# A change to a kernel

A Trainium2 kernel in raw Bass. Each change is traced through the code before it is run; then its result is given, and at the end why.

## The inputs

From the reference program:

~~~python
D_MODEL = 1024
BATCH = 1
SEQ = 1024
DEPTH = 2
MIX_WIDTH = D_MODEL
GROUP_WIDTH = MIX_WIDTH // 4
SSD_HEAD_DIM = 64
SSD_HEADS = GROUP_WIDTH // SSD_HEAD_DIM
SSD_N_GROUPS = 2
SSD_STATE = 128
SSD_CONV = 4
SSD_CHUNK = 128
SSD_XBC = GROUP_WIDTH + 2 * SSD_N_GROUPS * SSD_STATE
RET_HEAD_DIM = 64
RET_HEADS = GROUP_WIDTH // RET_HEAD_DIM
RET_CHUNK = 128
ROPE_BASE = 10000.0
LRU_BLOCKS = 4
LRU_BLOCK_DIM = GROUP_WIDTH // LRU_BLOCKS
LRU_CONV = 4
LRU_C = 8.0
GLA_HEADS = 4
GLA_VAL_DIM = GROUP_WIDTH // GLA_HEADS
GLA_KEY_DIM = GLA_VAL_DIM // 2
GLA_GATE_RANK = 16
GLA_GATE_NORM = 16.0
GLA_CHUNK = 64
D_FF = -(-8 * D_MODEL // (3 * 256)) * 256
DEEPNORM_ALPHA = (2 * DEPTH) ** 0.25
DEEPNORM_BETA = (8 * DEPTH) ** -0.25
EPS = 1e-5
IN_WIDTH = sum(IN_SPLITS)
kernel_name = 'hybrid_ssd_retnet_rglru_gla_deepnorm_adaln'
~~~

The reference program's inputs, by name, type and shape:

~~~text
x: float32 [1, 1024, 1024]
c: float32 [1, 1024]
positions: int32 [1, 1024]
w_ada: float32 [2, 1024, 6144]
b_ada: float32 [2, 6144]
w_in: float32 [2, 1024, 3348]
ssd_conv_w: float32 [2, 4, 768]
ssd_conv_b: float32 [2, 768]
ssd_dt_bias: float32 [2, 4]
ssd_a_log: float32 [2, 4]
ssd_d: float32 [2, 4]
ssd_norm_w: float32 [2, 256]
ret_norm_w: float32 [2, 256]
lru_conv_w: float32 [2, 4, 256]
lru_conv_b: float32 [2, 256]
lru_wa: float32 [2, 4, 64, 64]
lru_ba: float32 [2, 256]
lru_wx: float32 [2, 4, 64, 64]
lru_bx: float32 [2, 256]
lru_lambda: float32 [2, 256]
gla_wg2: float32 [2, 16, 128]
gla_bg: float32 [2, 128]
gla_norm_w: float32 [2, 256]
w_out: float32 [2, 1024, 1024]
ln1_w: float32 [2, 1024]
ln1_b: float32 [2, 1024]
ffn_w_up: float32 [2, 1024, 5632]
ffn_w_down: float32 [2, 2816, 1024]
ln2_w: float32 [2, 1024]
ln2_b: float32 [2, 1024]
~~~

## The kernel

This version passes the check below. Parts that the changes do not touch are left out, as marked.

~~~python
import math
from contextlib import ExitStack
import numpy as np
import concourse.bass as bass
import concourse.mybir as mybir
F32 = mybir.dt.float32
F32R = mybir.dt.float32r
I32 = mybir.dt.int32
ALU = mybir.AluOpType
ACT = mybir.ActivationFunctionType
P = 128
D = 1024
T = 1024
DEPTH = 2
KD = D // P
HALF = 512
# ... lines 17 to 20 left out
D_FF = 2816
NF = D_FF // P
PART = 6
# ... lines 24 to 30 left out
IN_SEGMENTS = [(COL_Z, 8), (COL_RET, 8), (COL_GLA_QKV, 4), (COL_GLA_R, 2), (COL_LRU_X, 2), (COL_LRU_GATE, 2)]
N_IN = sum(n for _, n in IN_SEGMENTS)
FULL_PARTS = NF // PART
LAST_PART = NF - FULL_PARTS * PART
N_TILES = N_IN + KD + 2 * NF + (FULL_PARTS + 1) * KD
ADA_PAIRS = 24
ROWS = {}
_n = 0
# ... lines 39 to 42 left out
    ROWS[_name] = (_n, _count)
    _n += _count
N_ROWS = _n
CONST = {}
_n = 0
# ... lines 48 to 146 left out
_n = 0
for _step in ORDER:
    UNIT[_step] = _n
    _n += UNITS_OF.get(_step[0], 0)
UNIT_OUT = _n
MISC = {}
_n = 0
# ... lines 154 to 168 stand in the diff
        self.sem = ctx.enter_context(nc.semaphore(name))
        self.name, self.layer, self.before, self.step = name, layer, before, step
        self.counted = 0
        Signal.all.append(self)
    def inc(self, instruction, times=1):
        self.counted += times
        instruction.then_inc(self.sem, self.step)
    def at(self, l, n):
        return l * (self.layer * self.step) + n * self.step + self.before * self.step
def build(nc, a, out):
    Signal.all = []
    ctx = ExitStack()
    with ctx:
        KB = 1024
# ... lines 183 to 188 left out
        def place(name, shape, dt=F32, at=None):
            if at is None:
                at = region(4 * int(np.prod(shape[1:])))
            return nc.alloc_sbuf_tensor_at(name, shape, dt, offset=at)
        op_hi = place("op_hi", [P, KD, T], F32R)
        op_lo = place("op_lo", [P, KD, T], F32R)
        ada_first = nc.alloc_sbuf_tensor_at("ada_first", [P, KD, 2 * D], F32, offset=place_at[0] - 64 * KB)
        w_raw = [place(f"w_raw{i}", [P, KD, P]) for i in range(2)]
        w_hi = [place(f"w_hi{i}", [P, KD, P], F32R) for i in range(2)]
        w_lo = [place(f"w_lo{i}", [P, KD, P], F32R) for i in range(2)]
        ada_raw = [place(f"ada_raw{i}", [P, 4, 256]) for i in range(2)]
        ada_sum = [place(f"ada_sum{i}", [P, 256]) for i in range(2)]
        X = region(32 * KB)
        Y = region(48 * KB)
        TMP = region(16 * KB)
        ax = place("ax", [P, KD, T], at=X)
        act_hi = place("act_hi", [P, PART, T], F32R, at=Y)
        act_lo = place("act_lo", [P, PART, T], F32R, at=Y + 24 * KB)
# ... lines 207 to 214 left out
        tmp = place("tmp", [P, 8, HALF], at=TMP)
# ... lines 216 to 226 left out
        par = place("par", [P, N_ROWS])
        par_rows = place("par_rows", [N_ROWS, P])
        b_ada = place("b_ada_columns", [P, DEPTH, 48])
# ... lines 230 to 235 stand in the diff
        lru_w = place("lru_w", [P, 2, 2, P])
        gate_w = place("gate_w", [16, P])
# ... lines 238 to 240 left out
        stat = place("stat", [P, 4, 32])
        te = place("te", [P, 8])
        ring = [ctx.enter_context(nc.psum_tensor(f"ring{i}", [P, HALF], F32)) for i in range(4)]
        core = [ctx.enter_context(nc.psum_tensor(f"core{i}", [P, HALF], F32)) for i in range(4)]
        residual = nc.dram_tensor("residual", (KD, P, T), F32, kind="Internal").ap()
        rotary = nc.dram_tensor("rotary", (2, P, T), F32, kind="Internal").ap()
        def signal(name, layer, before=0, step=1):
            return Signal(ctx, nc, name, layer, before, step)
# ... lines 249 to 257 left out
        split_done = signal("split_done", N_TILES)
        half_done = signal("half_done", N_TILES)
        tile_done = signal("tile_done", N_TILES, 2)
# ... lines 261 to 270 left out
        residual_loaded = signal("residual_loaded", 1, 0, 16)
        rotary_saved = signal("rotary_saved", 0, 1, 16)
# ... lines 273 to 280 stand in the diff
        conv_tanh = signal("conv_tanh", 6)
        small_copied = signal("small_copied", 2)
# ... lines 283 to 297 left out
        ln_dev = signal("ln_dev", 4)
        up_tanh = signal("up_tanh", 2 * NF)
        up_hi = signal("up_hi", 2 * NF)
        c_copied = signal("c_copied", 0, 1)
# ... lines 302 to 308 stand in the diff
        gla_final = signal("gla_final", 4)
        par_ready = signal("par_ready", 1)
# ... lines 311 to 333 left out
        sums_made = signal("sums_made", 32)
        ln_var = signal("ln_var", 4)
        ln_rstd = signal("ln_rstd", 4)
        ln_norm = signal("ln_norm", 32)
        up_act = signal("up_act", 2 * NF)
        up_lo = signal("up_lo", 2 * NF, 2)
        c_ready = signal("c_ready", 0, 1)
        mod_first = signal("mod_first", 0, 1)
# ... lines 342 to 345 left out
        ret_pre_done = signal("ret_pre_done", NCH)
        ret_b_done = signal("ret_b_done", NCH)
# ... lines 348 to 353 stand in the diff
            return const[rows, first:first + n]
        def col(name, i=0):
            first, _ = ROWS[name]
            return par[:, first + i:first + i + 1]
        ident, eps, one = cst("ident"), cst("eps"), cst("one")
        def chunk(c, n=CH):
            return slice(c * n, (c + 1) * n)
        def half_of(h):
            return slice(h * HALF, (h + 1) * HALF)
# ... lines 363 to 379 left out
        def _(sp):
# ... lines 381 to 393 left out
            sp.wait_ge(rotary_made.sem, 1)
            rotary_saved.inc(sp.dma_start(rotary.rearrange("a p t -> p a t"), angle[:, 2:4, :]))
            sp.wait_ge(rotary_saved.sem, 16)
            with sp.Fori(0, DEPTH) as l:
                def layer_of(name, at=None):
                    return a[name][bass.ds(l if at is None else at, 1)]
                def load_tile(slot, n, name, row0, rows, col0, times=1):
                    sp.wait_ge(raw_free[slot].sem, raw_free[slot].at(l, n))
# ... lines 402 to 404 left out
                def load_ada_pair(pair, layer, col0, times=1):
                    for q in range(2):
                        src = layer_of("w_ada", layer).rearrange("a m n -> (a m) n")[
                            512 * q:512 * q + 512, bass.ds(col0, 256)]
                        sp.wait_ge(ada_raw_free[q].sem, ada_raw_free[q].at(l, pair + (1 - q)))
                        ada_loaded[q].inc(sp.dma_start(ada_raw[q][:], src.rearrange("(k p) n -> p k n", p=P)), times)
                sp.wait_ge(ada_raw_free[0].sem, ada_raw_free[0].at(l, 0))
# ... lines 412 to 425 left out
                sp.wait_ge(zeroed.sem, 1)
                for m, name in enumerate(("lru_wa", "lru_wx")):
                    for k in range(4):
                        r = slice(64 * (k % 2), 64 * (k % 2) + 64)
# ... lines 430 to 436 stand in the diff
                def ada_source(pair):
                    return (None, 2048 + 256 * pair) if pair < 16 else ((l + 1) % DEPTH, 256 * (pair - 16))
                t = 0
                for first, count in IN_SEGMENTS:
# ... lines 441 to 467 left out
            for c in range(NCH):
                sp.wait_ge(out_copied.sem, 2 * c + 2)
                out_saved.inc(sp.dma_start(out[0, chunk(c), :], x_rows[:, c, :]))
            sp.wait_ge(out_saved.sem, 16 * NCH)
        @block.gpsimd
        def _(pool):
            zeroed.inc(pool.memset(lru_w[:], 0.0))
            for s in range(2):
                pool.sem_inc(raw_free[s].sem, 1)
                pool.sem_inc(ada_raw_free[s].sem, 1)
            pool.wait_ge(c_ready.sem, 1)
            with pool.Fori(0, DEPTH) as l:
                def split(slot, tile, rows, times=1):
# ... lines 481 to 484 left out
                    split_done.inc(pool.drain(), times)
                def sum_ada(pair, times):
                    raw = ada_raw[0]
                    pool.wait_ge(ada_loaded[0].sem, ada_loaded[0].at(l, pair + 1))
# ... lines 489 to 492 left out
                    pool.wait_ge(ada_sum_used.sem, ada_sum_used.at(l, pair))
                    ada_raw_free[0].inc(pool.tensor_tensor(ada_sum[0][:], raw[:, 0, :], raw[:, 1, :], ALU.add), times)
                    ada_summed[0].inc(pool.drain(), times)
                pool.wait_ge(small_loaded.sem, small_loaded.at(l, 2))
                pool.wait_ge(tile_done.sem, tile_done.at(l, 0))
# ... lines 498 to 500 left out
                pool.sem_inc(pool_passed.sem, 1)
# ... lines 502 to 530 left out
        def _(pe):
            pe.sem_inc(tile_done.sem, 2)
            pe.sem_inc(ada_sum_used.sem, 1)
            def transpose(out_, in_):
                return pe.transpose(out_, in_, ident[0:in_.shape[0], 0:in_.shape[0]])
# ... lines 536 to 542 left out
            for n in range(3, 19):
                h, k = divmod(n - 3, KD)
                if n >= 4:
                    pe.wait_ge(bank_free[n % 4].sem, n // 4)
# ... lines 547 to 552 left out
            pe.wait_ge(bank_free[3].sem, 19 // 4)
# ... lines 554 to 561 left out
            with pe.Fori(0, DEPTH) as l:
                def enter(unit4, bank):
                    pe.wait_ge(bank_free[bank].sem, bank_free[bank].at(l, unit4))
                    return ring[bank]
# ... lines 566 to 568 left out
                def large(ps, slot, rows, hi, lo):
                    for k in range(rows):
                        pe.matmul(ps[:], w_hi[slot][:, k, :], hi(k), start=(k == 0), stop=False)
                        pe.matmul(ps[:], w_hi[slot][:, k, :], lo(k), start=False, stop=False)
                        last = pe.matmul(ps[:], w_lo[slot][:, k, :], hi(k), start=False, stop=(k == rows - 1))
                    return last
                def operand(h):
                    return (lambda k: op_hi[:, k, half_of(h)]), (lambda k: op_lo[:, k, half_of(h)])
                for step in ORDER:
                    kind, n = step[0], (step[1] if len(step) > 1 else 0)
                    if kind == "params":
                        pe.wait_ge(rows_loaded.sem, rows_loaded.at(l, 15))
                        ps = bank_of(step)
                        unit_done.inc(transpose(ps[:, 0:N_ROWS], par_rows[:]))
                    elif kind == "small":
                        if n == 0:
                            pe.wait_ge(small_split.sem, small_split.at(l, 1))
# ... lines 586 to 592 stand in the diff
                            last = pe.matmul(ps[:], w_l, hi(k), start=False, stop=(k == KD - 1))
                        unit_done.inc(last)
                    elif kind == "proj":
                        h = step[2]
                        if h == 0:
                            pe.wait_ge(split_done.sem, split_done.at(l, n + 1))
# ... lines 599 to 776 left out
                    elif kind == "lru":
                        pe.wait_ge(lru_xr.sem, lru_xr.at(l, n + 1))
                        u = 0
                        for h in range(2):
                            for m in range(2):
                                ps = bank_of(step, u)
# ... lines 783 to 830 stand in the diff
                        for s in range(2):
                            pe.wait_ge(split_done.sem, split_done.at(l, (i + t2) * 2 + (s + 1)))
                            for h in range(2):
                                ps = enter(i + unit4, 2 * s + h)
                                last = large(ps, s, size, lambda k: act_hi[:, k, half_of(h)],
                                             lambda k: act_lo[:, k, half_of(h)])
                                (tile_done if h else half_done).inc(last, times * KD // 2)
                u4, t2 = UNIT_FFN // 4, (N_IN + KD) // 2
                with pe.Fori(0, FULL_PARTS) as part:
                    ffn_part(part * (PART + 4) + u4, part * (PART + 4) + t2, PART, FULL_PARTS)
                    ffn_down(part * (PART + 4) + (u4 + PART), part * (PART + 4) + (t2 + PART), PART,
# ... lines 842 to 850 stand in the diff
                for i in range(4):
                    last = transpose(ring[n % 4][:, chunk(i)], ax[:, 4 * g + i, chunk(c)])
                unit_done.inc(last, 0)
        @block.scalar
        def _(act):
            def f(out_, in_, func, **k):
                return act.activation(out_, in_, func, **k)
            act.wait_ge(c_copied.sem, 1)
            c_tanh.inc(f(c_col[:, 1, :], c_col[:, 0, :], ACT.Tanh, scale=0.5), 1)
            for n in range(3, 19):
# ... lines 861 to 871 stand in the diff
                def products(step, i=0):
                    u = UNIT[step] + i
                    if step[0] == "proj":
                        wait(tile_done if step[2] else half_done, step[1] + 1)
                    else:
                        wait(unit_done, MISC[step] + i + 1)
# ... lines 878 to 902 stand in the diff
                    if kind == "params":
                        ps = products(step)
                        free(step, f(par[:], ps[:, 0:N_ROWS], ACT.Copy))
                        wait(heads_loaded, 3)
                        f(head_par[:, 0:4], head_par[:, 0:4], ACT.Exp)
                        lam = col("lru_lambda")
                        act.drain()
                        first = ROWS["lru_lambda"][0]
                        lam = par[:, first:first + 2]
# ... lines 912 to 1032 left out
                    elif kind == "y_split":
                        h, k = divmod(n, KD)
                        if k == 0:
                            wait(tile_done if h else half_done, N_IN)
# ... lines 1037 to 1041 left out
                            wait(gla_final, 2 * h + k - 5)
                        if n == 8:
# ... lines 1044 to 1074 stand in the diff
                            act.wait_ge((tile_done if h else half_done).sem,
                                        (tile_done if h else half_done).at(l, (i + t2) * 2 + 1))
                            act.wait_ge(up_lo.sem, up_lo.at(l, (i + f0) * 2 + (h - 1)))
                            up_tanh.inc(f(tmp[:, h, :], ring[2 * h][:], ACT.Tanh, scale=0.5), times * size)
# ... lines 1079 to 1084 left out
                t2 = (N_IN + KD) // 2
                with act.Fori(0, FULL_PARTS) as part:
                    ffn_part(part * (PART + 4) + t2, part * PART, PART, FULL_PARTS)
                    with act.Fori(0, KD // 2) as i:
                        for s in range(2):
                            n2 = i + part * (PART + 4) + (t2 + PART)
# ... lines 1091 to 1097 stand in the diff
                f(x_rows[:, c, half_of(g)], ring[n % 4][:], ACT.Copy, scale=1 / ALPHA)
                bank_free[n % 4].inc(act.drain(), 0)
                out_copied.inc(act.drain(), 0)
        @block.vector
        def _(dve):
            def tt(out_, a_, b_, op):
                return dve.tensor_tensor(out_, a_, b_, op)
            def ts(out_, a_, s0, s1, op0, op1=ALU.bypass):
                return dve.tensor_scalar(out_, a_, s0, s1, op0, op1) if s1 is not None else \
                    dve.tensor_scalar(out_, a_, s0, None, op0)
            def stt(out_, a_, s, b_, op0, op1):
                return dve.scalar_tensor_tensor(out=out_, in0=a_, scalar=s, in1=b_, op0=op0, op1=op1)
# ... lines 1110 to 1127 left out
            dve.sem_inc(up_lo.sem, 2)
            dve.wait_ge(unit_done.sem, 1)
            bank_free[0].inc(dve.tensor_copy(c_col[:, 0, :], ring[0][:, 0:KD]), 0)
            c_copied.inc(dve.drain(), 1)
            for l in range(DEPTH):
                dve.wait_ge(unit_done.sem, 2 + l)
# ... lines 1134 to 1158 left out
            rotary_made.inc(ts(angle[:, 2, :], angle[:, 2, :], -2.0, 1.0, ALU.mult, ALU.add), 0)
            dve.wait_ge(unit_done.sem, UNITS_0)
# ... lines 1161 to 1166 stand in the diff
                def products(step, i=0):
                    u = UNIT[step] + i
                    if step[0] == "proj":
                        wait(tile_done if step[2] else half_done, step[1] + 1)
                    elif step[0] == "ada":
                        wait(ada_sum_used, step[1] + 1)
                    else:
                        wait(unit_done, MISC[step] + i + 1)
# ... lines 1175 to 1188 stand in the diff
                        dve.drain()
                        last = stt(out_[:, s:T], in_[:, 0:T - s], weight(s), out_[:, s:T], ALU.mult, ALU.add)
                    return last
                gate_n = 0
                for step in ORDER:
                    kind, n = step[0], (step[1] if len(step) > 1 else 0)
                    if kind == "params":
# ... lines 1196 to 1213 left out
                        first = ROWS["lru_bx"][0]
# ... lines 1215 to 1241 left out
                    elif kind == "ada":
                        ps = products(step)
                        to, first = (mod, 2 * n) if n < 16 else (mod_next, 2 * n - 32)
                        free(step, tt(to[:, first:first + 2], ps[:, 0:2], b_mod[:, 2 * n:2 * n + 2], ALU.add))
                        if n == ADA_PAIRS - 1:
                            dve.drain()
                            ts(mod[:, 16:24], mod[:, 16:24], 1.0, 1 / ALPHA, ALU.add, ALU.mult)
# ... lines 1249 to 1254 stand in the diff
                            gate_n += 1
                            wait(gate_tanh, gate_n)
                            o = y[:, gate_slot[n], half_of(h)]
                            free(step, stt(o, o, 1.0, ring[UNIT[step] % 4][:], ALU.add, ALU.mult))
# ... lines 1259 to 1483 left out
                    elif kind == "y_split":
                        h, k = divmod(n, KD)
                        wait(y_hi, n + 1)
                        y_lo.inc(tt(op_lo[:, k, half_of(h)], y[:, k, half_of(h)],
                                    op_hi[:, k, half_of(h)].bitcast(F32), ALU.subtract))
                def add_products(d, h, bank, signal, tile, gate):
# ... lines 1490 to 1546 stand in the diff
                            n = (i + f0) * 2 + (h + 1)
                            dve.wait_ge(up_tanh.sem, up_tanh.at(l, n))
                            bank_free[2 * h].inc(stt(tmp[:, 2 + h, :], tmp[:, h, :], 1.0, ring[2 * h][:],
                                                     ALU.add, ALU.mult), times * size)
                            done = tile_done if h else half_done
                            dve.drain()
                            dve.wait_ge(done.sem, done.at(l, (i + t2) * 2 + 2))
                            bank_free[2 * h + 1].inc(tt(tmp[:, 4 + h, :], tmp[:, 2 + h, :], ring[2 * h + 1][:],
                                                        ALU.mult), times * size)
                            up_act.inc(dve.drain(), times * size)
                            dve.wait_ge(up_hi.sem, up_hi.at(l, n))
                            hidden = lambda t: t[:, bass.ds(i, 1), half_of(h)].rearrange("p a t -> p (a t)")
                            up_lo.inc(tt(hidden(act_lo), tmp[:, 4 + h, :], hidden(act_hi).bitcast(F32),
                                         ALU.subtract), times * size)
# ... lines 1561 to 1566 stand in the diff
                            bank_free[bank].inc(add_products(
                                d, h, bank, tile_done if h else half_done,
# ... lines 1569 to 1575 stand in the diff
        "ssd_d", "ssd_norm_w", "ret_norm_w", "lru_conv_w", "lru_conv_b", "lru_wa", "lru_ba", "lru_wx", "lru_bx",
        "lru_lambda", "gla_wg2", "gla_bg", "gla_norm_w", "w_out", "ln1_w", "ln1_b", "ffn_w_up", "ffn_w_down",
        "ln2_w", "ln2_b"]
def kernel(**inputs):
# ... lines 1580 to 1584 left out
    arrays, args = {}, {}
    for name in _INS + ["const"]:
        v = constants() if name == "const" else _np.ascontiguousarray(inputs[name])
        arrays[f"in_{name}"] = v
        args[name] = nc.dram_tensor(f"in_{name}", v.shape, _mybir.dt.from_np(v.dtype), kind="ExternalInput").ap()
# ... lines 1590 to 1593 left out
~~~

## The check

Each version is built for the chip and then run in the instruction-level simulator with its race detector on. The run must end, and the outputs must be finite and agree with the reference within bounds. A version can fail by a data race, a semaphore race, a deadlock, NaN or inf, wrong values, a read of memory that it has not written, or a refusal by the build. The simulator fills memory that was never written with NaN and refuses most reads of bytes that still belong to an earlier tile.

## Change 1, to the kernel above

~~~diff
--- before.py
+++ after.py
@@ -154,15 +154,12 @@
 for _step in ORDER:
     MISC[_step] = _n
     _n += 0 if _step[0] in ("proj", "ada") else UNITS_OF.get(_step[0], 0)
-MISC_LN1 = _n
-MISC_LN2 = MISC_LN1 + 8
-N_MISC = MISC_LN2 + 8
-UNIT_LN1 = UNIT_OUT + 2 * KD
-UNIT_FFN = UNIT_LN1 + 8
-UNIT_LN2 = UNIT_FFN + 4 * NF + 2 * KD * (FULL_PARTS + 1)
-UNITS = UNIT_LN2 + 8
+N_MISC = _n
+UNIT_FFN = UNIT_OUT + 2 * KD
+UNITS = UNIT_FFN + 4 * NF + 2 * KD * (FULL_PARTS + 1)
 UNITS_0 = 20
-assert UNIT_FFN % 4 == 0 and UNIT_LN2 % 4 == 0 and UNITS % 4 == 0 and UNITS_0 % 4 == 0
+assert UNIT_FFN % 4 == 0 and UNITS % 4 == 0 and UNITS_0 % 4 == 0
+NORM_UNITS = [divmod(i, 2) for i in range(2 * KD - 4)] + [(KD - 2, 0), (KD - 1, 0), (KD - 2, 1), (KD - 1, 1)]
 class Signal:
     all = []
     def __init__(self, ctx, nc, name, layer, before=0, step=1):
@@ -230,6 +227,7 @@
         b_ada_rows = place("b_ada_rows", [48, DEPTH, P])
         mod = place("mod", [P, 32])
         mod_next = place("mod_next", [P, 16])
+        fold = place("fold", [P, 4, KD])
         b_mod = place("b_mod", [P, 48])
         c_rows = place("c_rows", [KD, P])
         c_col = place("c_col", [P, 2, KD])
@@ -273,8 +271,8 @@
         rotary_loaded = signal("rotary_loaded", 1, 0, 16)
         bank_free = [signal(f"bank_free{i}", UNITS // 4, UNITS_0 // 4) for i in range(4)]
         unit_done = signal("unit_done", N_MISC, UNITS_0)
-        ax_ready = signal("ax_ready", 16, 16)
-        h_value = signal("h_value", 32)
+        ax_half1 = signal("ax_half1", 2, 1)
+        h_value = signal("h_value", 32, 16)
         y_hi = signal("y_hi", 16)
         gate_tanh = signal("gate_tanh", 12)
         raw_copied = signal("raw_copied", 36)
@@ -302,7 +300,8 @@
         c_tanh = signal("c_tanh", 0, 1)
         angle_sin = signal("angle_sin", 0, 1)
         out_copied = signal("out_copied", 0, 16)
-        h_lo = signal("h_lo", 32)
+        ax_half0 = signal("ax_half0", 2, 1)
+        h_lo = signal("h_lo", 32, 16)
         y_lo = signal("y_lo", 16)
         y_final = signal("y_final", 2)
         lru_final = signal("lru_final", 4)
@@ -348,6 +347,8 @@
         gla_pre_done = signal("gla_pre_done", NCH)
         gla_b_done = signal("gla_b_done", NCH)
         gla_c_done = signal("gla_c_done", NCH)
+        ln_summed = signal("ln_summed", 4)
+        ln_spread = signal("ln_spread", 4)
         out_saved = signal("out_saved", 0, 8, 16)
         def cst(name, rows=slice(None)):
             first, n = CONST[name]
@@ -430,7 +431,8 @@
                         lru_w_loaded.inc(sp.dma_start(lru_w[r, m, k // 2, r],
                                                       layer_of(name).rearrange("a k i j -> (a k) i j")[k]))
                 lru_w_loaded.inc(sp.dma_start(gate_w[:], layer_of("gla_wg2").rearrange("a r n -> (a r) n")))
-                sp.wait_ge(ax_ready.sem, ax_ready.at(l, 0))
+                sp.wait_ge(ax_half0.sem, ax_half0.at(l, 0))
+                sp.wait_ge(ax_half1.sem, ax_half1.at(l, 0))
                 residual_saved.inc(sp.dma_start(residual.rearrange("k p t -> p k t"), ax[:]))
                 sp.wait_ge(tile_done.sem, tile_done.at(l, 0))
                 rotary_loaded.inc(sp.dma_start(cos_sin[:], rotary.rearrange("a p t -> p a t")))
@@ -586,7 +588,7 @@
                         ps = bank_of(step)
                         hi, lo = operand(n)
                         for k in range(KD):
-                            pe.wait_ge(h_lo.sem, h_lo.at(l, 8 * n + k + 1))
+                            pe.wait_ge(h_lo.sem, h_lo.at(l, 8 * n + k - 15))
                             w_h, w_l = (t[:, k * 48:k * 48 + P] for t in (small_hi, small_lo))
                             pe.matmul(ps[:], w_h, hi(k), start=(k == 0), stop=False)
                             pe.matmul(ps[:], w_h, lo(k), start=False, stop=False)
@@ -783,48 +785,62 @@
                                 unit_done.inc(pe.matmul(ps[:], lru_w[:, m, n, :], gb[:, 2 + n, half_of(h)],
                                                         start=True, stop=True))
                                 u += 1
-                with pe.Fori(0, KD // 2) as i:
-                    for s in range(2):
-                        pe.wait_ge(split_done.sem, split_done.at(l, i * 2 + (N_IN + s + 1)))
-                        for h in range(2):
-                            u = UNIT_OUT + 2 * s + h
-                            ps = enter(i + u // 4, u % 4)
-                            hi, lo = operand(h)
-                            for k in range(KD):
-                                pe.wait_ge(y_lo.sem, y_lo.at(l, 8 * h + k + 1))
-                                pe.matmul(ps[:], w_hi[s][:, k, :], hi(k), start=(k == 0), stop=False)
-                                pe.matmul(ps[:], w_hi[s][:, k, :], lo(k), start=False, stop=False)
-                                last = pe.matmul(ps[:], w_lo[s][:, k, :], hi(k), start=False, stop=(k == KD - 1))
-                            (tile_done if h else half_done).inc(last, KD // 2)
-                def layer_norm(which, unit):
-                    for h in range(2):
-                        pe.wait_ge(sums_made.sem, sums_made.at(l, 16 * which + 15 + h))
-                        for q in range(2):
-                            ps = enter((unit + q) // 4, (unit + q) % 4)
-                            for c in range(4):
-                                last = pe.matmul(ps[:, c:c + 1], tmp[:, 2 * q + h, chunk(c)], one, start=True, stop=True)
-                            unit_done.inc(last)
-                        pe.wait_ge(ln_rstd.sem, ln_rstd.at(l, 2 * which + h + 1))
-                        for q in range(2):
-                            ps = enter((unit + 2 + q) // 4, (unit + 2 + q) % 4)
-                            for c in range(4):
-                                last = transpose(ps[:, chunk(c)], stat[:, q, c:c + 1].to_broadcast([P, P]))
-                            unit_done.inc(last)
-                        unit += 4
-                layer_norm(0, UNIT_LN1)
+                def ln_sums(which, h):
+                    pe.wait_ge(sums_made.sem, sums_made.at(l, 16 * which + (16 if h else 14)))
+                    for q in range(2):
+                        for c in range(4):
+                            last = pe.matmul(core[2 * h][:, 4 * q + c:4 * q + c + 1], tmp[:, 2 * q + h, chunk(c)], one,
+                                             start=True, stop=True)
+                    ln_summed.inc(last)
+                def ln_wide(which, h):
+                    pe.wait_ge(ln_rstd.sem, ln_rstd.at(l, 2 * which + h + 1))
+                    for q in range(2):
+                        for c in range(4):
+                            last = transpose(core[2 * h + q][:, chunk(c)],
+                                             stat[:, 2 * h + q, c:c + 1].to_broadcast([P, P]))
+                    ln_spread.inc(last)
+                def before_norm(which, pair, unit4, tile2, rows, hi, lo, ready):
+                    last_pair = isinstance(pair, int)
+                    for d, h in (NORM_UNITS[-4:] if last_pair else NORM_UNITS[:4]):
+                        s, i = d % 2, (NORM_UNITS.index((d, h)) % 4)
+                        if h == 0:
+                            pe.wait_ge(split_done.sem, split_done.at(l, tile2 * 2 + (s + 1)))
+                        if (d, h) == (KD - 1, 1):
+                            ln_sums(which, 0)
+                        ps = enter(unit4, i)
+                        for k in range(rows):
+                            ready(h, k)
+                            pe.matmul(ps[:], w_hi[s][:, k, :], hi(h, k), start=(k == 0), stop=False)
+                            pe.matmul(ps[:], w_hi[s][:, k, :], lo(h, k), start=False, stop=False)
+                            last = pe.matmul(ps[:], w_lo[s][:, k, :], hi(h, k), start=False, stop=(k == rows - 1))
+                        (tile_done if h else half_done).inc(last, 1 if last_pair else KD // 2 - 1)
+                    if last_pair:
+                        ln_wide(which, 0)
+                        ln_sums(which, 1)
+                        ln_wide(which, 1)
+                def projection_and_norm(which, unit4, tile2, rows, hi, lo, ready):
+                    with pe.Fori(0, KD // 2 - 1) as i:
+                        before_norm(which, i, i + unit4, i + tile2, rows, hi, lo, ready)
+                    n = KD // 2 - 1
+                    before_norm(which, n, n + unit4, n + tile2, rows, hi, lo, ready)
+                projection_and_norm(0, UNIT_OUT // 4, N_IN // 2, KD,
+                                    lambda h, k: op_hi[:, k, half_of(h)], lambda h, k: op_lo[:, k, half_of(h)],
+                                    lambda h, k: pe.wait_ge(y_lo.sem, y_lo.at(l, 8 * h + k + 1)))
                 def ffn_part(unit4, t2, size, times):
                     with pe.Fori(0, size) as i:
                         for h in range(2):
-                            hi, lo = operand(h)
                             for s in range(2):
                                 if h == 0:
                                     pe.wait_ge(split_done.sem, split_done.at(l, (i + t2) * 2 + (s + 1)))
-                                if h == 0 and s == 0:
-                                    pe.wait_ge(h_lo.sem, h_lo.at(l, 24))
-                                if h == 1 and s == 0:
-                                    pe.wait_ge(h_lo.sem, h_lo.at(l, 32))
                                 ps = enter(i + unit4, 2 * h + s)
-                                (tile_done if h else half_done).inc(large(ps, s, KD, hi, lo), times * size)
+                                for k in range(KD):
+                                    if s == 0:
+                                        pe.wait_ge(h_lo.sem, h_lo.at(l, 8 * h + k + 1))
+                                    hi, lo = op_hi[:, k, half_of(h)], op_lo[:, k, half_of(h)]
+                                    pe.matmul(ps[:], w_hi[s][:, k, :], hi, start=(k == 0), stop=False)
+                                    pe.matmul(ps[:], w_hi[s][:, k, :], lo, start=False, stop=False)
+                                    last = pe.matmul(ps[:], w_lo[s][:, k, :], hi, start=False, stop=(k == KD - 1))
+                                (tile_done if h else half_done).inc(last, times * size)
                 def ffn_down(unit4, t2, size, lo_count, times):
                     with pe.Fori(0, KD // 2) as i:
                         pe.wait_ge(up_lo.sem, lo_count)
@@ -842,9 +858,11 @@
                              up_lo.at(l, (part + 1) * (2 * PART)), FULL_PARTS)
                 done = FULL_PARTS * (PART + 4)
                 ffn_part(u4 + done, t2 + done, LAST_PART, 1)
-                ffn_down(u4 + done + LAST_PART, t2 + done + LAST_PART, LAST_PART, up_lo.at(l, 2 * NF), 1)
-                layer_norm(1, UNIT_LN2)
-            pe.wait_ge(ax_ready.sem, ax_ready.at(DEPTH, 0))
+                projection_and_norm(1, u4 + done + LAST_PART, t2 + done + LAST_PART, LAST_PART,
+                                    lambda h, k: act_hi[:, k, half_of(h)], lambda h, k: act_lo[:, k, half_of(h)],
+                                    lambda h, k: pe.wait_ge(up_lo.sem, up_lo.at(l, 2 * NF)) if k == 0 else None)
+            pe.wait_ge(ax_half0.sem, ax_half0.at(DEPTH, 0))
+            pe.wait_ge(ax_half1.sem, ax_half1.at(DEPTH, 0))
             for n in range(2 * NCH):
                 c, g = divmod(n, 2)
                 pe.wait_ge(bank_free[n % 4].sem, bank_free[n % 4].at(DEPTH, n // 4))
@@ -861,11 +879,19 @@
                 h, k = divmod(n - 3, KD)
                 act.wait_ge(unit_done.sem, n + 1)
                 bank_free[n % 4].inc(f(ax[:, k, half_of(h)], ring[n % 4][:], ACT.Copy, scale=ALPHA), 0)
-            act.sem_inc(ax_ready.sem, 15)
-            act.drain().then_inc(ax_ready.sem, 1)
+            ax_half1.inc(act.drain(), 0)
             act.wait_ge(angle_ready.sem, 1)
             f(angle[:, 2, :], angle[:, 0, :], ACT.Sin, scale=0.5)
             angle_sin.inc(f(angle[:, 3, :], angle[:, 0, :], ACT.Sin), 0)
+            act.wait_ge(mod_first.sem, 1)
+            for n in range(2 * KD):
+                h, k = divmod(n, KD)
+                if n >= 2:
+                    act.wait_ge(h_lo.sem, n - 1)
+                args = dict(scale=mod_next[:, 8 + k:9 + k], bias=mod_next[:, k:k + 1])
+                f(tmp[:, 6 + n % 2, :], ax[:, k, half_of(h)], ACT.Identity, **args)
+                f(op_hi[:, k, half_of(h)], ax[:, k, half_of(h)], ACT.Identity, **args)
+                h_value.inc(act.drain(), 0)
             with act.Fori(0, DEPTH) as l:
                 def wait(signal, n):
                     act.wait_ge(signal.sem, signal.at(l, n))
@@ -878,25 +904,12 @@
                     return ring[u % 4]
                 def free(step, instruction, i=0):
                     bank_free[(UNIT[step] + i) % 4].inc(instruction)
-                def split_h(first, scale, shift):
-                    for h in range(2):
-                        for k in range(KD):
-                            n = 8 * h + k
-                            if n >= 2:
-                                wait(h_lo, first + n - 1)
-                            args = dict(scale=scale[:, k:k + 1], bias=shift[:, k:k + 1])
-                            f(tmp[:, 6 + n % 2, :], ax[:, k, half_of(h)], ACT.Identity, **args)
-                            f(op_hi[:, k, half_of(h)], ax[:, k, half_of(h)], ACT.Identity, **args)
-                            h_value.inc(act.drain())
                 def weight_hi(tile, slot, n, times=1):
                     act.wait_ge(raw_loaded[slot].sem, raw_loaded[slot].at(l, n + 1))
                     act.wait_ge(tile_done.sem, tile_done.at(l, tile - 1))
                     w_hi_made.inc(f(w_hi[slot][:], w_raw[slot][:], ACT.Copy), times)
                 for s in range(2):
                     weight_hi(s, s, 0)
-                act.wait_ge(mod_first.sem, 1)
-                wait(ax_ready, 0)
-                split_h(0, mod_next[:, 8:16], mod_next[:, 0:8])
                 copied = 0
                 for step in ORDER:
                     kind, n = step[0], (step[1] if len(step) > 1 else 0)
@@ -1044,31 +1057,46 @@
                             wait(gla_final, 4)
                             residual_loaded.inc(act.dma_start(ax[:], residual.rearrange("k p t -> p k t")))
                         y_hi.inc(f(op_hi[:, k, half_of(h)], y[:, k, half_of(h)], ACT.Copy))
-                def layer_norm(which, weight, bias, tile0, slot0):
-                    for i in range(16):
-                        d, h = divmod(i, 2)
-                        if h == 1 and (which == 0 or d < KD - 2):
-                            tile = tile0 + d + 2
-                            weight_hi(tile, d % 2, slot0 + d // 2 + 1)
+                def layer_norm(which, tile0, slot0):
+                    def next_weight(d):
+                        if which == 0 or d < KD - 2:
+                            weight_hi(tile0 + d + 2, d % 2, slot0 + d // 2 + 1)
+                    def deviation(h):
+                        wait(ln_var, 2 * which + h + 1)
+                        s_ = stat[:, 2 * h + 1, 0:4]
+                        ln_dev.inc(f(s_, s_, ACT.Sqrt, bias=eps))
+                    for i, (d, h) in enumerate(NORM_UNITS):
+                        if h == 1 and i < 12:
+                            next_weight(d)
                         wait(z_made, 16 * which + i + 1)
                         if i >= 2:
                             wait(sums_made, 16 * which + i - 1)
                         z_sq.inc(f(tmp[:, 4 + i % 2, :], ax[:, d, half_of(h)], ACT.Square))
-                    for h in range(2):
-                        wait(ln_var, 2 * which + h + 1)
-                        ln_dev.inc(f(stat[:, 1, 0:4], stat[:, 1, 0:4], ACT.Sqrt, bias=eps))
-                        for k in range(KD):
-                            wait(ln_norm, 16 * which + 8 * h + k + 1)
-                            last = f(ax[:, k, half_of(h)], ax[:, k, half_of(h)], ACT.Identity,
-                                     scale=weight[:, k:k + 1], bias=bias[:, k:k + 1])
-                            if which:
-                                ax_ready.inc(last)
-                def rows(name):
-                    first, count = ROWS[name]
-                    return par[:, first:first + count]
-                layer_norm(0, rows("ln1_w"), rows("ln1_b"), N_IN, N_IN // 2)
-                act.drain()
-                split_h(16, mod[:, 16:24], mod[:, 8:16])
+                        if i == 13:
+                            f(te[:, 0:1], eps, ACT.Sqrt)
+                        if i == 14:
+                            deviation(0)
+                            next_weight(KD - 2)
+                    next_weight(KD - 1)
+                    def split_h(h, ks):
+                        for k in ks:
+                            n = 16 * which + 8 * h + k
+                            wait(ln_norm, n + 1)
+                            wait(h_lo, n - 1)
+                            args = dict(scale=fold[:, 2 * which, k:k + 1], bias=fold[:, 2 * which + 1, k:k + 1])
+                            f(tmp[:, 6 + n % 2, :], ax[:, k, half_of(h)], ACT.Identity, **args)
+                            f(op_hi[:, k, half_of(h)], ax[:, k, half_of(h)], ACT.Identity, **args)
+                            h_value.inc(act.drain())
+                    split_h(0, range(2))
+                    deviation(1)
+                    split_h(0, range(2, KD))
+                    split_h(1, range(KD))
+                    first = ROWS["ln2_w" if which else "ln1_w"][0]
+                    for k in range(KD):
+                        last = f(ax[:, k, half_of(1)], ax[:, k, half_of(1)], ACT.Identity,
+                                 scale=par[:, first + k:first + k + 1], bias=par[:, first + KD + k:first + KD + k + 1])
+                    ax_half1.inc(act.drain())
+                layer_norm(0, N_IN, N_IN // 2)
                 def ffn_part(t2, f0, size, times):
                     with act.Fori(0, size) as i:
                         for h in range(2):
@@ -1091,7 +1119,7 @@
                             weight_hi(n2 * 2 + (2 + s), s, n2 + 1, FULL_PARTS * KD // 2)
                 ffn_part(t2 + FULL_PARTS * (PART + 4), FULL_PARTS * PART, LAST_PART, 1)
                 t2 += FULL_PARTS * (PART + 4) + LAST_PART
-                layer_norm(1, rows("ln2_w"), rows("ln2_b"), 2 * t2, t2)
+                layer_norm(1, 2 * t2, t2)
             for n in range(2 * NCH):
                 c, g = divmod(n, 2)
                 act.wait_ge(unit_done.sem, unit_done.at(DEPTH, n + 1))
@@ -1161,6 +1189,12 @@
             bank_free[3].inc(tt(mod_next[:], ring[3][:, 0:16], b_ada[:, 0, 0:16], ALU.add), 0)
             dve.drain()
             mod_first.inc(ts(mod_next[:, 8:16], mod_next[:, 8:16], 1.0, 1 / ALPHA, ALU.add, ALU.mult), 0)
+            dve.sem_inc(ax_half0.sem, 1)
+            for n in range(2 * KD):
+                h, k = divmod(n, KD)
+                dve.wait_ge(h_value.sem, n + 1)
+                h_lo.inc(tt(op_lo[:, k, half_of(h)], tmp[:, 6 + n % 2, :],
+                            op_hi[:, k, half_of(h)].bitcast(F32), ALU.subtract), 0)
             with dve.Fori(0, DEPTH) as l:
                 def wait(signal, n):
                     dve.wait_ge(signal.sem, signal.at(l, n))
@@ -1175,14 +1209,6 @@
                     return ring[u % 4]
                 def free(step, instruction, i=0):
                     bank_free[(UNIT[step] + i) % 4].inc(instruction)
-                def split_h(first):
-                    for h in range(2):
-                        for k in range(KD):
-                            n = 8 * h + k
-                            wait(h_value, first + n + 1)
-                            h_lo.inc(tt(op_lo[:, k, half_of(h)], tmp[:, 6 + n % 2, :],
-                                        op_hi[:, k, half_of(h)].bitcast(F32), ALU.subtract))
-                split_h(0)
                 def convolve(out_, in_, weight, bias):
                     ts(out_, in_, weight(0), bias, ALU.mult, ALU.add)
                     for s in range(1, 4):
@@ -1249,6 +1275,13 @@
                             ts(mod_next[:, 8:16], mod_next[:, 8:16], 1.0, 1 / ALPHA, ALU.add, ALU.mult)
                             ts(mod[:, 24:32], mod[:, 24:32], 0.5, None, ALU.mult)
                             dve.drain()
+                            for q, (scale, shift) in enumerate(((mod[:, 16:24], mod[:, 8:16]),
+                                                                (mod_next[:, 8:16], mod_next[:, 0:8]))):
+                                first = ROWS["ln2_w" if q else "ln1_w"][0]
+                                tt(fold[:, 2 * q, :], par[:, first:first + KD], scale, ALU.mult)
+                                tt(fold[:, 2 * q + 1, :], par[:, first + KD:first + 2 * KD], scale, ALU.mult)
+                                dve.drain()
+                                tt(fold[:, 2 * q + 1, :], fold[:, 2 * q + 1, :], shift, ALU.add)
                     elif kind == "proj":
                         h = step[2]
                         if n in silu_tiles:
@@ -1490,57 +1523,76 @@
                     dve.wait_ge(signal.sem, signal.at(l, tile))
                     o = ax[:, d, half_of(h)]
                     return stt(o, ring[bank][:], gate[:, d:d + 1], o, ALU.mult, ALU.add)
-                def layer_norm(which, unit, misc, bank0, tile0, gate):
+                def layer_norm(which, tile0, gate):
                     def add_square(i):
-                        d, h = divmod(i, 2)
+                        d, h = NORM_UNITS[i]
                         wait(z_sq, 16 * which + i + 1)
                         q = tmp[:, 2 + h, :]
                         if d == 0:
                             sums_made.inc(dve.tensor_copy(q, tmp[:, 4 + i % 2, :]))
                         else:
                             sums_made.inc(tt(q, q, tmp[:, 4 + i % 2, :], ALU.add))
-                    for i in range(16):
-                        d, h = divmod(i, 2)
-                        bank = (bank0 + i) % 4
-                        bank_free[bank].inc(add_products(d, h, bank, tile_done if h else half_done, tile0 + d + 1, gate))
+                    def statistics(h):
+                        wait(ln_summed, 2 * which + h + 1)
+                        ts(stat[:, 2 * h, 0:4], core[2 * h][:, 0:4], 1 / D, None, ALU.mult)
+                        dve.drain()
+                        tt(stat[:, 2 * h, 4:8], stat[:, 2 * h, 0:4], stat[:, 2 * h, 0:4], ALU.mult)
+                        dve.drain()
+                        stt(stat[:, 2 * h + 1, 0:4], core[2 * h][:, 4:8], 1 / D, stat[:, 2 * h, 4:8],
+                            ALU.mult, ALU.subtract)
+                        ln_var.inc(dve.drain())
+                    def reciprocal(h):
+                        wait(ln_dev, 2 * which + h + 1)
+                        ln_rstd.inc(dve.reciprocal(stat[:, 2 * h + 1, 0:4], stat[:, 2 * h + 1, 0:4]))
+                    def lo(n):
+                        h, k = divmod(n, KD)
+                        wait(h_value, 16 * which + n + 1)
+                        h_lo.inc(tt(op_lo[:, k, half_of(h)], tmp[:, 6 + n % 2, :],
+                                    op_hi[:, k, half_of(h)].bitcast(F32), ALU.subtract))
+                    def normalise(h, ks):
+                        for k in ks:
+                            if k == 0:
+                                wait(ln_spread, 2 * which + h + 1)
+                            o = ax[:, k, half_of(h)]
+                            tt(o, o, core[2 * h][:], ALU.subtract)
+                            if 8 * h + k >= 2:
+                                lo(8 * h + k - 2)
+                            dve.drain()
+                            tt(o, o, core[2 * h + 1][:], ALU.mult)
+                            ln_norm.inc(dve.drain())
+                    for i, (d, h) in enumerate(NORM_UNITS):
+                        bank_free[i % 4].inc(add_products(d, h, i % 4, tile_done if h else half_done,
+                                                          tile0 + d + 1, gate))
                         z_made.inc(dve.drain())
                         o = tmp[:, h, :]
                         if d == 0:
                             dve.tensor_copy(o, ax[:, d, half_of(h)])
                         else:
                             tt(o, o, ax[:, d, half_of(h)], ALU.add)
+                        if i == 15:
+                            normalise(0, range(1))
                         if i:
                             add_square(i - 1)
+                        if i == 14:
+                            statistics(0)
+                            reciprocal(0)
+                    dve.drain()
                     add_square(15)
-                    for h in range(2):
-                        wait(unit_done, misc + 1)
-                        ps = ring[unit % 4]
-                        bank_free[unit % 4].inc(ts(stat[:, 0, 0:4], ps[:, 0:4], 1 / D, None, ALU.mult))
-                        dve.drain()
-                        tt(stat[:, 2, 0:4], stat[:, 0, 0:4], stat[:, 0, 0:4], ALU.mult)
-                        dve.drain()
-                        wait(unit_done, misc + 2)
-                        ps = ring[(unit + 1) % 4]
-                        bank_free[(unit + 1) % 4].inc(stt(stat[:, 1, 0:4], ps[:, 0:4], 1 / D, stat[:, 2, 0:4],
-                                                          ALU.mult, ALU.subtract))
-                        ln_var.inc(dve.drain())
-                        wait(ln_dev, 2 * which + h + 1)
-                        ln_rstd.inc(dve.reciprocal(stat[:, 1, 0:4], stat[:, 1, 0:4]))
-                        wait(unit_done, misc + 4)
-                        mean, rstd = ring[(unit + 2) % 4], ring[(unit + 3) % 4]
-                        for k in range(KD):
-                            o = ax[:, k, half_of(h)]
-                            last = tt(o, o, mean[:], ALU.subtract)
-                            if k == KD - 1:
-                                bank_free[(unit + 2) % 4].inc(last)
-                            dve.drain()
-                            tt(o, o, rstd[:], ALU.mult)
-                            ln_norm.inc(dve.drain())
-                        bank_free[(unit + 3) % 4].inc(dve.drain())
-                        unit, misc = unit + 4, misc + 4
+                    normalise(0, range(1, 2))
+                    statistics(1)
+                    normalise(0, range(2, 4))
+                    reciprocal(1)
+                    normalise(0, range(4, KD))
+                    normalise(1, range(KD))
+                    lo(14)
+                    lo(15)
+                    first = ROWS["ln2_w" if which else "ln1_w"][0]
+                    for k in range(KD):
+                        ts(ax[:, k, half_of(0)], ax[:, k, half_of(0)], par[:, first + k:first + k + 1],
+                           par[:, first + KD + k:first + KD + k + 1], ALU.mult, ALU.add)
+                    ax_half0.inc(dve.drain())
                 dve.wait_ge(residual_loaded.sem, residual_loaded.at(l, 1))
-                layer_norm(0, UNIT_LN1, MISC_LN1, UNIT_OUT % 4, N_IN, mod[:, 0:8])
-                split_h(16)
+                layer_norm(0, N_IN, mod[:, 0:8])
                 def ffn_part(t2, f0, size, times):
                     with dve.Fori(0, size) as i:
                         for h in range(2):
@@ -1561,6 +1613,7 @@
                 t2 = (N_IN + KD) // 2
                 with dve.Fori(0, FULL_PARTS) as part:
                     ffn_part(part * (PART + 4) + t2, part * PART, PART, FULL_PARTS)
+                    dve.wait_ge(ax_half1.sem, ax_half1.at(l, 1))
                     for d in range(KD):
                         for h in range(2):
                             bank = (2 * d + h) % 4
@@ -1569,7 +1622,7 @@
                                 (part * (PART + 4) + (t2 + PART)) * 2 + (d + 1), mod[:, 24:32]), FULL_PARTS)
                 t2 += FULL_PARTS * (PART + 4)
                 ffn_part(t2, FULL_PARTS * PART, LAST_PART, 1)
-                layer_norm(1, UNIT_LN2, MISC_LN2, 0, 2 * (t2 + LAST_PART), mod[:, 24:32])
+                layer_norm(1, 2 * (t2 + LAST_PART), mod[:, 24:32])
         wrong = [(s.name, s.layer, s.counted) for s in Signal.all if s.layer and s.layer != s.counted]
         assert not wrong, wrong
 _INS = ["x", "c", "positions", "w_ada", "b_ada", "w_in", "ssd_conv_w", "ssd_conv_b", "ssd_dt_bias", "ssd_a_log",
~~~

### Trace

1. The hunks in order.
 - Unit table: the layer-norm units leave UNITS and MISC, and NORM_UNITS is added.
 - `fold` [P,4,KD] is placed in SBUF.
 - `ax_ready` becomes `ax_half0`/`ax_half1`, `h_value` and `h_lo` get before=16, and `ln_summed` and `ln_spread` are new.
 - SP waits on both ax halves before saving the residual.
 - PE: `h_lo` indices shift, the out projection and last FFN-down merge with the norm, and statistics move to `core`.
 - ACT: first split moved ahead of the loop, new `layer_norm` with Sqrt preload in `te`, split from `fold`, final affine on half 1.
 - DVE: first `lo` pass moved ahead of the loop, `fold` made at the last ada pair, statistics and normalise interleaved, final affine on half 0 reading `par`, and a wait on `ax_half1` in the FFN.

2. Units and banks. NORM_UNITS has 0..11 = (0,0),(0,1)..(5,1), then (6,0),(7,0),(6,1),(7,1). PE takes `ring[0..3]` per group of four, and DVE frees `i % 4`, four times per bank per norm. UNITS loses only the layer-norm units, and per full FFN part PART+4 groups remain. `tile_done` gets 2·3 in the loop plus 2, which is 8, and `half_done` likewise. The counts agree.

3. `h_lo` values. The preamble gives 16. In layer 0 the small step waits for 0+16+8n+k-15 = 8n+k+1, from 1 to 16. The FFN waits for 16+8h+k+1, from 17 to 32. Layer 1's small step waits for 33..48, which LN2 supplies. `h_value` follows the same numbers, and 32 increments per layer match the declared count.

4. Can the norm lock up? At i=14 DVE runs `add_square(13)` (sums_made 14) and then `statistics(0)`. PE, after unit (6,1), does `ln_sums(which, 0)`, which waits for 14. ACT's `deviation(0)` follows its square 14 and waits for ln_var 1; `reciprocal(0)` then gets ln_dev 1. PE runs (7,1) and `ln_wide(0)`. DVE at i=15 needs (7,1) and ln_spread 1, both reachable. ACT splits n=0,1 on ln_norm 1,2 and then waits for ln_var 2. DVE reaches `statistics(1)` after normalising k=1; it needs ln_summed 2, which PE issues after sums_made 16. k=2 and k=3 run `lo(0)` and `lo(1)`, whose h_value is out by then. `reciprocal(1)` needs ACT's second deviation, which comes before split n=2. No cycle is found.

5. Weight slots. `next_weight(6)` at i=14 waits for tile0+7 tiles done, met by (6,1). `next_weight(7)` after i=15 waits for (7,1). Slot 0 is therefore not overwritten before its h=1 matmuls, even in the swapped order.

6. PSUM `core`. `ln_wide(0)` writes `core[0]` and `core[1]` after ln_rstd 1, behind DVE's drained reads of `core[0][:, 0:8]`. `ln_sums(1)` uses `core[2]` while DVE reads 0 and 1, so the banks differ. LN sums are ones-matmuls with start=True on disjoint columns, and nothing accumulates there, so cleared bits do no harm, as the Trainium skill's PSUM page states. The next mixers' core use sits behind `h_lo`, which follows `normalise(1, ...)`.

7. Same-engine reads on DVE. Does the swapped order put two adds into `tmp[:, 2]` or `tmp[:, 0]` back to back? For i=12,13 each add is preceded by `z_made.inc(dve.drain())`. `add_square(14)` and `add_square(15)` both write `tmp[:, 3]`, and a `dve.drain()` stands between them. In normalise, a drain separates subtract from multiply.

8. `fold`, `op_hi` and `ax`. `fold` is written by DVE at the last ada pair, before the `z_made` signals that ACT meets on its way to reading it. In the norm, `op_hi` is rewritten only after ln_spread, behind every projection matmul on PE. DVE's affine on half 0 of `ax` comes after `lo(15)`, which waits for all ACT splits of the layer's norm. ACT's affine on half 1 comes after all ln_norm counts. The FFN's `add_products` on half 1 waits for `ax_half1.at(l, 1)` = 2l+2, which ACT's LN1 drain gives. SP waits for both halves before saving. These accesses are ordered.

9. `par` is a new read for DVE at the end of LN2: `ts(ax[:, k, half_of(0)], ..., par[:, first + k:first + k + 1], par[:, first + KD + k:...])` for k=0..7. It comes after `lo(15)`, so no `h_lo` count covers it; only `ax_half0.inc(dve.drain())` does. In the old text both layer-norm affines ran on ACT, which also writes `par`, and ACT's own `wait(ax_ready, 0)` and the drains in `split_h`, ahead of params, covered them. What now orders layer 1's write of `par` behind DVE's layer-0 read?

10. Follow the writer. In layer 1 ACT does `weight_hi(s, s, 0)` for s=0,1, waiting on raw_loaded and on tile_done (PE). It then enters ORDER; at params it does `ps = products(step)`, which is `wait(unit_done, ...)`, then `free(step, f(par[:], ps[:, 0:N_ROWS], ACT.Copy))`. PE's params transpose waits for `rows_loaded.at(l, 15)` and, through `bank_of`, for a ring bank. That bank's last DVE release before layer 1 is an `add_products` of LN2, earlier than the affine. The waits on `ax_half0` that are visible are SP's before `residual_saved` and PE's at the end of the kernel. ACT has none.

11. Could a left-out line close it? SP's row loads lie in or near omitted lines 412–425; the printed `ax_half0` wait stands after the `lru_w` and `gate_w` loads. ORDER itself is left out. If params follows the small steps, those need `h_lo` 33..48, still before the affine on DVE. A layer-1 DVE release ahead of params would order it, but DVE's own parameter uses (ada biases, `fold`) suggest params comes early. On the printed lines the write after read is unordered. ACT has eight half-1 affines of its own to run first, so values would probably survive by timing; a detector looks at ordering, not at luck.

12. Preamble. ACT's splits read `mod_next` after mod_first, and `op_hi` overlays `ada_first`, whose PE reads precede that signal. DVE's `lo` pass uses n%2 slots with `h_lo` n-1. These close.

13. Weighing. Counts, banks and the new interleaving hold, and no deadlock is seen. The riskiest access is DVE's late read of `par` against ACT's copy into it in layer 1. No printed semaphore joins them, so the forecast is a data race, subject to the unseen ORDER and SP lines.

Verdict before the run: it fails with a data race (chance of passing: 33 in 100).

### Result

The version failed with a data race.

~~~text
RaceCondition: Single-core race (core 0)
WRITE(par_99) without proper synchronization with prior op READ(par_99) which is DVE instruction #1022, but this WRITE is only synchronized with DVE instructions through #1019.
Prior Instruction I-13644 : DVE TensorScalarPtr out=[dt.float32@ax_62_set:[[8192, 128], [1, 512]]] in=[dt.float32@ax_62_set:[[8192, 128], [1, 512]], dt.float32@par_99_set+69:[[85, 128], [1, 1]], dt.float32@par_99_set+77:[[85, 128], [1, 1]]] op0=AluOpType.mult reverse0=False op1=AluOpType.add reverse1=False apply_transpose=False is_tensor_scalar_addr=False is_scalar_tensor_tensor=False is_tensor_tensor_scan=False negate_second_output=False 
Current Instruction I-7304 : ACT Activation wait:S[unit_done]>=R[Activation_tmp_7301] out=[dt.float32@par_99_set:[[85, 128], [1, 85]]] in=[dt.float32@ring0_set:[[512, 128], [1, 85]], 0, 1, 0] func=ActivationFunctionType.Copy  update:S[bank_free0]++1
~~~

## Trying a fix

Steps 9 to 11 found this fault. The READ(par_99), DVE #1022, takes columns +69 and +77: the first half-0 affine of LN2. The WRITE is ACT's I-7304 in params, whose `unit_done` wait covers DVE only through #1019. ACT must also wait for `ax_half0`.

~~~diff
--- before.py
+++ after.py
@@ -916,4 +916,5 @@
                     if kind == "params":
                         ps = products(step)
+                        wait(ax_half0, 0)
                         free(step, f(par[:], ps[:, 0:N_ROWS], ACT.Copy))
                         wait(heads_loaded, 3)
~~~

The new wait asks for 2l+1: 1 from DVE's `sem_inc` in layer 0, and 3 in layer 1, which only the drain after all eight LN2 affines supplies. DVE reaches both without ACT's params step, so no cycle appears. The next increment, in LN1, depends on later ACT work, so the count is not raced. No signal total changes. The remaining risk is a second race that this one hid, perhaps in left-out lines. Chance of passing: 87 in 100.

The patched version passed the check.

The run confirms that `wait(ax_half0, 0)` closes the reported race and that no other fault shows in the simulator; the patched version was not run on a chip. It cures the fault and keeps the whole change. ACT's copy into `par` can no longer overlap DVE's LN2 affines. "ACT must also wait" is too strong: the same wait on PE before the params transpose would reach ACT through `unit_done`; that place was not run. The #1019 in the message is the reach of everything that orders the WRITE, not of the `unit_done` wait alone; ACT's own earlier waits on DVE, such as those on `ln_norm`, count too.

## Why change 1 failed

The deciding rule is that engines run independently unless a semaphore joins them; it stands in the Trainium skill's architecture overview. The kernel before the change ran both affines on ACT, `scale=weight[:, k:k + 1], bias=bias[:, k:k + 1]`, and ACT's own `wait(ax_ready, 0)` and the drains in `split_h`, ahead of params, put the later copy behind them. A chip has the same hazard: DVE could scale with layer 1's weights.

The trace in hindsight. The forecast was right. Steps 9 and 10 decided it. The recounted numbers hold too: `h_lo` 33 to 48 for layer 1's small steps, 6 + 2 = 8 tile counts per norm, `ax_half1.at(l, 1)` = 2l+2.

Step 11 rested on the left-out ORDER and SP lines. The result settles it: no hidden wait orders the copy behind the affine, and params likely precedes the small steps. Its timing remark stays untested. The patched version passed with one wait added, so the check found no second fault behind this one.

To carry over. When a read of a buffer moves from the engine that also rewrites it to another engine, find the semaphore, or the chain of semaphores, that orders the next loop trip's write behind the moved read; the writing engine's waits on its own work and its drains do not by themselves cover it.
